# A change to a kernel

A Trainium2 kernel in Tile for eight cores. Each change is traced through the code before it is run; then its result is given, and at the end why.

## The inputs

From the reference program:

~~~python
D_MODEL = 1024
BATCH = 1
SEQ = 1024
DEPTH = 1
HEAD_DIM = 64
ATTN_HEADS = 8
ATTN_WIDTH = ATTN_HEADS * HEAD_DIM
ROPE_DIM = HEAD_DIM // 4
ROPE_THETA = 500000.0
DILATED_PATTERNS = ((128, 1), (512, 4), (2048, 16))
HG_HEADS = 4
HG_EXPAND = 128
HG_VDIM = 128
HG_KDIM = HG_HEADS * HG_EXPAND
HG_WIDTH = HG_HEADS * HG_VDIM
HG_CHUNK = 64
MIX_WIDTH = ATTN_WIDTH + HG_WIDTH
IN_SIZES = (ATTN_WIDTH, ATTN_WIDTH, ATTN_WIDTH, HG_KDIM, HG_KDIM, HG_WIDTH, HG_WIDTH)
IN_COLS = sum(IN_SIZES)
D_FF = 2816
EPS = 1e-6
NEG_INF = -1e30
kernel_name = 'hymba_longnet_hgrn2_macaron_block'
_drawn_inputs = setup_float32
def setup_float32(seed: int = 0) -> dict:
    key = jax.random.key(0)
    ks = jax.random.split(key, 20)
    f32 = jnp.float32
    def nrm(k, shape, fan_in):
        return jax.random.normal(k, shape, f32) * (fan_in ** -0.5)
    def gain(k, shape):
        return 1.0 + 0.02 * jax.random.normal(k, shape, f32)
    return {
        'x': jax.random.normal(ks[0], (BATCH, SEQ, D_MODEL), f32),
        'ffn1_norm': gain(ks[1], (DEPTH, D_MODEL)),
        'ffn1_w1': nrm(ks[2], (DEPTH, D_MODEL, D_FF), D_MODEL),
        'ffn1_w3': nrm(ks[3], (DEPTH, D_MODEL, D_FF), D_MODEL),
        'ffn1_w2': nrm(ks[4], (DEPTH, D_FF, D_MODEL), D_FF),
        'mix_norm': gain(ks[5], (DEPTH, D_MODEL)),
        'w_in': nrm(ks[6], (DEPTH, D_MODEL, IN_COLS), D_MODEL),
        'q_norm': gain(ks[7], (DEPTH, HEAD_DIM)),
        'k_norm': gain(ks[8], (DEPTH, HEAD_DIM)),
        'hg_lb_logits': 0.1 * jax.random.normal(ks[9], (DEPTH + 1, HG_KDIM), f32),
        'hg_out_norm': gain(ks[10], (DEPTH, HG_VDIM)),
        'w_out': nrm(ks[11], (DEPTH, MIX_WIDTH, D_MODEL), MIX_WIDTH),
        'ffn2_norm': gain(ks[12], (DEPTH, D_MODEL)),
        'ffn2_w1': nrm(ks[13], (DEPTH, D_MODEL, D_FF), D_MODEL),
        'ffn2_w3': nrm(ks[14], (DEPTH, D_MODEL, D_FF), D_MODEL),
        'ffn2_w2': nrm(ks[15], (DEPTH, D_FF, D_MODEL), D_FF),
    }
def setup_float32(seed=0):
    import zlib
    import numpy as np
    out = dict(_drawn_inputs(seed))
    spreads = {}
    factors = {'ffn1_norm': 5.018,
     'mix_norm': 3.17,
     'q_norm': 8.0,
     'k_norm': 8.0,
     'hg_out_norm': 6.46,
     'ffn2_norm': 7.812}
    for name, (base, spread) in spreads.items():
        noise = np.random.default_rng([zlib.crc32(name.encode()), seed]).standard_normal(out[name].shape)
        drawn = base * np.exp(spread * noise) if base else spread * noise
        out[name] = __import__('jax').numpy.asarray(drawn.astype(out[name].dtype))
    for name, factor in factors.items():
        out[name] = (out[name] * factor).astype(out[name].dtype)
    return out
def setup_inputs():
    return {k: jnp.asarray(v).astype(jnp.bfloat16) for k, v in setup_float32(0).items()}
~~~

## The kernel

This version passes the check below.

~~~python
import math
import ml_dtypes
import numpy as np
import concourse.bass as bass
import concourse.tile as tile
from concourse import mybir
from concourse.libnrt import PhysicalAddress, get_dma_mask_from_physical
from concourse.replica_groups import logical_to_physical_core_id
BF = mybir.dt.bfloat16
F32 = mybir.dt.float32
ALU = mybir.AluOpType
ACTF = mybir.ActivationFunctionType
GROUP = [list(range(8))]
EPS = 1e-6
S = 1024
D = 1024
FL = 1408
NJ = FL // 128
def input_shard_spec():
    return {
        "ffn1_w1": (None, None, "hbm"),
        "ffn1_w3": (None, None, "hbm"),
        "ffn1_w2": (None, "hbm", None),
        "ffn2_w1": (None, None, "hbm"),
        "ffn2_w3": (None, None, "hbm"),
        "ffn2_w2": (None, "hbm", None),
    }
def _constants():
    bf = ml_dtypes.bfloat16
    c = {}
    blk = np.kron(np.eye(2), np.ones((64, 64)))
    rot = np.zeros((128, 128), np.float32)
    for b in (0, 64):
        for i in range(8):
            rot[b + i + 8, b + i] = -1.0
            rot[b + i, b + i + 8] = 1.0
    s_, t_ = np.meshgrid(np.arange(128), np.arange(128), indexing="ij")
    mask = (s_ // 64 == t_ // 64) & (s_ <= t_)
    c["pack"] = np.concatenate([blk, rot, mask], axis=1).astype(bf)
    inv = np.float32(500000.0) ** (-np.arange(0, 16, 2, dtype=np.float32) / np.float32(16))
    ang = np.arange(S, dtype=np.float32)[None, :] * inv[:, None].astype(np.float32)
    c["rope"] = np.concatenate([np.concatenate([f(ang)] * 2) for f in (np.cos, np.sin)], axis=1).astype(np.float32)
    d = np.arange(128)[:, None] - (np.arange(S)[None, :] - 896)
    cnt = (
        ((d >= 0) & (d <= 128)).astype(np.float64)
        + ((d >= 0) & (d <= 512) & (d % 4 == 0))
        + ((d >= 0) & (d % 16 == 0))
    )
    c["logc"] = np.where(cnt > 0, np.log(np.maximum(cnt, 1)), -1e30).astype(bf)
    return c
def kernel(tc, ins, outs):
    nc = tc.nc
    out = outs[0]
    con = {k: nc.inline_tensor(v, name="c_" + k) for k, v in _constants().items()}
    with tc.sbuf_pool(name="sb", bufs=1) as sb, tc.sbuf_pool(name="wk", bufs=1) as wk, \
            tc.psum_pool(name="ps", bufs=1) as pp:
        with tc.manual_schedule(engines={mybir.EngineType.SP, mybir.EngineType.Pool}):
            _body(tc, nc, ins, out, con, sb, wk, pp)
def _body(tc, nc, ins, out, con, sb, wk, pp):
    mm, act, dve, pool = nc.tensor.matmul, nc.scalar.activation, nc.vector, nc.gpsimd
    cnt = [0]
    def nm(s):
        cnt[0] += 1
        return f"{s}{cnt[0]}"
    BANKS = {"bk": 3, "n": 1, "mx": 4}
    def psum(shape, tag, dt=F32):
        return pp.tile(shape, dt, name=nm(tag), tag=tag, bufs=BANKS[tag])
    def tmp(shape, dt, tag, bufs=1):
        return wk.tile(shape, dt, name=nm(tag), tag=tag, bufs=bufs)
    w_in = ins["w_in"]
    pid = nc.sync.partition_id()
    par = (pid // 2) * 2 + 1 - pid % 2
    head = pid // 2
    recvY = [sb.tile([128, 512], BF, name=f"recvY{c}") for c in range(2)]
    hA = [wk.tile([128, 8, 512], BF, name=f"hA{c}", tag=f"hA{c}", bufs=1) for c in range(2)]
    mr = [sb.tile([128, 8, 64], BF, name=f"mr{c}") for c in range(2)]
    h2 = [sb.tile([128, 2, 8, 64], BF, name=f"h2{c}") for c in range(2)]
    recvZ = [sb.tile([128, 512], BF, name=f"recvZ{c}") for c in range(2)]
    oT = [sb.tile([128, 8, 256], BF, name=f"oT{h}") for h in range(2)]
    PIECES = (((0, 512), (512, 512)), ((0, 256), (256, 256), (512, 256), (768, 256)))
    oAll = [nc.dram_tensor(f"oAll{o}", [8, 64, w], BF) for o, w in PIECES[0]]
    shared = [t[:] for t in recvY + hA + mr] + [t[:, 1] for t in h2] + [t[:] for t in recvZ]
    shared += [o[:, :, :] for o in oAll] + [t[:] for t in oT]
    nwr = sb.tile([32, 128], BF, name="nwr")
    ident = sb.tile([128, 128], BF, name="ident")
    pack = sb.tile([128, 3, 128], BF, name="pack")
    blk, rotT, mask = (pack[:, i] for i in range(3))
    rope = sb.tile([128, 2, S], F32, name="rope")
    cos, sin = rope[:, 0], rope[:, 1]
    logc = sb.tile([128, S], BF, name="logc")
    onesb = sb.tile([128, 128], BF, name="onesb")
    ones = sb.tile([128, 128], BF, name="ones")
    eps = sb.tile([128, 1], F32, name="eps")
    one1 = sb.tile([128, 1], F32, name="one1")
    nwa = sb.tile([8, 128], BF, name="nwa")
    nc.scalar.dma_start(out=nwa[:], in_=ins["ffn1_norm"][0].rearrange("(k p) -> k p", p=128))
    xo = tmp([128, 2, D], BF, "k4", 2)
    x3 = ins["x"][0].rearrange("(c r) d -> c r d", c=2)
    apid = nc.scalar.partition_id()
    apar = (apid // 2) * 2 + 1 - apid % 2
    nc.sync.dma_start(out=xo[:, 0], in_=x3[:, bass.ds(pid * 64, 64), :])
    nc.scalar.dma_start(out=xo[:, 1], in_=x3[:, bass.ds(apar * 64, 64), :])
    nc.scalar.preload_act_table_set("natural_log_exp_and_others")
    pool.memset(ident[:], 0.0)
    pool.affine_select(out=ident[:], in_=ident[:], compare_op=ALU.not_equal, fill=1.0, base=0,
                       pattern=[[-1, 128]], channel_multiplier=1)
    dve.memset(nwr[:], 0.0)
    dve.memset(ones[:], 1.0)
    dve.memset(onesb[:], 1.0)
    dve.memset(onesb[0:64], 0.0)
    dve.memset(eps[:], EPS)
    dve.memset(one1[:], 1.0)
    ahead = apid // 2
    nc.scalar.dma_start(out=nwr[25:27, :], in_=ins["hg_lb_logits"][:, bass.ds(ahead * 128, 128)])
    for i, n in ((1, "mix_norm"), (2, "ffn2_norm")):
        pool.dma_start(out=nwr[i * 8:(i + 1) * 8, :], in_=ins[n][0].rearrange("(k p) -> k p", p=128))
    pool.dma_start(out=nwr[24:25, 0:64], in_=ins["q_norm"][0:1, :])
    pool.dma_start(out=nwr[24:25, 64:128], in_=ins["k_norm"][0:1, :])
    pool.dma_start(out=nwr[27:28, :], in_=ins["hg_out_norm"][0:1, :])
    pool.dma_start(out=nwr[28:29, 0:64], in_=ins["hg_out_norm"][0:1, 64:128])
    pool.dma_start(out=nwr[28:29, 64:128], in_=ins["hg_out_norm"][0:1, 0:64])
    qT = sb.tile([128, S], BF, name="qT")
    kT = sb.tile([128, S], BF, name="kT")
    va = sb.tile([128, 8, 64], BF, name="va")
    ibd = sb.tile([128, 8, 2, 64], BF, name="ibd")
    itk = sb.tile([128, 8, 64], BF, name="itk")
    stf = [sb.tile([128, 9, 64], F32, name="stf0")] * 2
    pool.memset(ibd[:], 0.0)
    pool.memset(stf[0][:, 0], 0.0)
    pool.memset(rope[:, 0], 1.0)
    pool.memset(rope[:, 1], 0.0)
    ident2 = sb.tile([128, 128], BF, name="ident2")
    CB = ((0, 256), (256, 384), (640, 384), (1024, 384))
    FW = {1: {}, 2: {}}
    def load_up(n, bi):
        o, w = CB[bi]
        for nmw in ("w1", "w3"):
            t = wk.tile([128, 8, w], BF, name=nm(nmw), tag=f"{nmw}b{bi}", bufs=1)
            nc.sync.dma_start(
                out=t[:], in_=ins[f"ffn{n}_{nmw}"][0, :, o:o + w].rearrange("(k p) f -> p k f", p=128))
            for jj in range(w // 128):
                FW[n][nmw, o // 128 + jj] = t[:, :, jj * 128:(jj + 1) * 128]
    def load_down(n):
        w2 = wk.tile([128, NJ, D], BF, name=nm("w2"), tag="w2", bufs=1)
        for d0 in (0, 512):
            nc.sync.dma_start(
                out=w2[:, :, d0:d0 + 512],
                in_=ins[f"ffn{n}_w2"][0, :, d0:d0 + 512].rearrange("(j p) d -> p j d", p=128))
        FW[n]["w2"] = w2
    for bi in range(4):
        load_up(1, bi)
    load_down(1)
    def col_slice(t, lo, base, n):
        nc.sync.dma_start(out=t[:, :, lo:lo + n],
                          in_=w_in[0, :, bass.ds(base, n)].rearrange("(k p) f -> p k f", p=128))
    wqk = sb.tile([128, 8, 128], BF, name="wqk")
    whf = sb.tile([128, 8, 128], BF, name="whf")
    whq = sb.tile([128, 8, 128], BF, name="whq")
    wvi = sb.tile([128, 8, 128], BF, name="wvi")
    tick = sb.tile([1, 8], BF, name="tick")
    col_slice(wqk, 0, pid * 64, 64)
    col_slice(wqk, 64, pid * 64 + 512, 64)
    col_slice(whf, 0, head * 128 + 2048, 128)
    col_slice(whq, 0, head * 128 + 1536, 128)
    col_slice(wvi, 0, pid * 64 + 1024, 64)
    col_slice(wvi, 64, pid * 64 + 2560, 64)
    def after(i, ap):
        nc.sync.dma_start(out=tick[:, i:i + 1], in_=ap)
    nw = sb.tile([128, 32], F32, name="nw")
    na = sb.tile([128, 8], F32, name="na")
    xT = sb.tile([128, 8, 128], BF, name="xT")
    xw = tmp([128, 8, 256], BF, "k4", 2)
    sq1 = tmp([128, 8, 256], BF, "hx")
    nap = psum([128, 8], "n", BF)
    nc.tensor.transpose(nap[:], nwa[:], ident[0:8, 0:8])
    dve.tensor_copy(na[:], nap[:])
    for g in range(4):
        tp = psum([128, 2, 256], "bk", BF)
        for kk in range(2):
            for o in range(2):
                k = g * 2 + kk
                nc.tensor.transpose(tp[:, kk, o * 128:(o + 1) * 128], xo[:, o, k * 128:(k + 1) * 128], ident[:])
        for kk in range(2):
            k = g * 2 + kk
            dve.tensor_scalar(xw[:, k], tp[:, kk], na[:, k:k + 1], None, ALU.mult)
        act(sq1[:, g * 2:g * 2 + 2], tp[:], ACTF.Square)
        act(xT[:, g * 2:g * 2 + 2], tp[:, :, 0:128], ACTF.Copy)
    def rstd_from(ss, shape, n, rtag="nf"):
        r = tmp(shape, F32, rtag, 7 if rtag == "f512" else 3)
        act(r[:], ss, ACTF.Ln, scale=1.0 / n, bias=eps[0:shape[0]])
        act(r[:], r[:], ACTF.Exp, scale=-0.5)
        return r
    ssp = psum([128, 256], "n")
    for k in range(8):
        mm(ssp[:], ones[:], sq1[:, k], start=(k == 0), stop=(k == 7))
    hx = tmp([128, 8, 256], BF, "hx")
    r1 = rstd_from(ssp[:], [128, 256], D)
    for g in range(4):
        gs = slice(g * 2, g * 2 + 2)
        dve.tensor_tensor(hx[:, gs], xw[:, gs], r1[:].unsqueeze(1).to_broadcast([128, 2, 256]), ALU.mult)
    def sw1(h1, shape):
        xc = tmp(shape, F32, "sg", 4)
        e = tmp(shape, F32, "sg", 4)
        dve.tensor_scalar(xc[:], h1, -40.0, None, ALU.max)
        act(e[:], xc[:], ACTF.Exp, scale=-1.0)
        act(e[:], e[:], ACTF.Ln, bias=one1[:])
        act(e[:], e[:], ACTF.Exp, scale=-1.0)
        return xc, e
    def sw2(xc, e, h3, dst):
        dve.tensor_tensor(xc[:], xc[:], e[:], ALU.mult)
        dve.tensor_tensor(dst, xc[:], h3, ALU.mult)
    def swiglu(h1, h3, dst, shape):
        xc, e = sw1(h1, shape)
        sw2(xc, e, h3, dst)
    with tc.collective(replica_groups=GROUP, shared_outs=shared, sems=24) as cc:
        sems = list(cc.sems)
        def pair_send(dst, src):
            s_ = sems.pop()
            n = 0
            for arm in tc.SwitchCoreId([mybir.EngineType.Pool], n=128):
                pa = PhysicalAddress.from_phys(logical_to_physical_core_id(arm.logical ^ 1, arm.node_id_4))
                m = get_dma_mask_from_physical(arm.pa.phys, pa.phys)
                n = max(n, bin(m).count("1"))
                cc.remote_dma(dst, src, remote_sem=s_, pid=pa.pnc, routing_id=pa.rid, dma_engine_mask=m)
            cc.wait_inc(s_, n, acquire=[dst])
        def bcast(dst, src, repeat=None, rearrange=None):
            s_ = sems.pop()
            kw = {"repeat": repeat} if repeat else {"rearrange": rearrange}
            inc = cc.remote_dma_broadcast_einops(dst, src, remote_sem=s_, **kw)
            cc.wait_inc(s_, inc, acquire=[dst])
        a1 = tmp([128, NJ, 256], BF, "a")
        a1v = a1[:].rearrange("p j (o c t) -> p j c o t", o=2, c=2)
        xTv = xT[:].rearrange("p k (c t) -> p c k t", c=2)
        hxv = hx[:].rearrange("p k (o c t) -> p k c o t", o=2, c=2)
        def up1(j):
            src = xw if j < 2 else hx
            ph = psum([128, 2, 256], "mx" if j % 2 else "bk")
            for i, w in enumerate(("w1", "w3")):
                for k in range(8):
                    mm(ph[:, i], FW[1][w, j][:, k], src[:, k], start=(k == 0), stop=(k == 7))
            if j < 2:
                hr = tmp([128, 2, 256], F32, "nf", 3)
                dve.tensor_tensor(hr[:], ph[:], r1[:].unsqueeze(1).to_broadcast([128, 2, 256]), ALU.mult)
                ph = hr
            swiglu(ph[:, 0], ph[:, 1], a1[:, j], [128, 256])
        def up_mm(n, j0, j1, rhs, tag):
            ph = psum([128, j1 - j0, 2, 2, 64], tag)
            for jj in range(j1 - j0):
                for i, w in enumerate(("w1", "w3")):
                    for k in range(8):
                        mm(ph[:, jj, i], FW[n][w, j0 + jj][:, k], rhs(k), start=(k == 0), stop=(k == 7))
            return ph
        def up_chunk(n, j0, j1, rhs, dst, tag="bk"):
            nj = j1 - j0
            ph = up_mm(n, j0, j1, rhs, tag)
            swiglu(ph[:, :, 0], ph[:, :, 1], dst, [128, nj, 2, 64])
        for j in range(2):
            up1(j)
        nwp = psum([128, 32], "n", BF)
        nc.tensor.transpose(nwp[:], nwr[:], ident[0:32, 0:32])
        dve.tensor_copy(nw[:], nwp[:])
        qkw = sb.tile([128, 1], F32, name="qkw")
        dve.tensor_scalar(qkw[0:64], nw[0:64, 24:25], 0.125, None, ALU.mult)
        dve.tensor_copy(qkw[64:128], nw[64:128, 24:25])
        lbd = sb.tile([128, 4], F32, name="lbd")
        dve.tensor_tensor(lbd[:, 0:1], nw[:, 26:27], nw[:, 25:26], ALU.subtract)
        dve.tensor_scalar(lbd[:, 0:1], lbd[:, 0:1], 40.0, -40.0, ALU.min, ALU.max)
        act(lbd[:, 1:2], lbd[:, 0:1], ACTF.Exp, scale=-1.0)
        act(lbd[:, 1:2], lbd[:, 1:2], ACTF.Ln, bias=one1[:])
        dve.tensor_tensor(lbd[:, 2:3], lbd[:, 0:1], lbd[:, 1:2], ALU.add)
        lb = sb.tile([128, 1], F32, name="lb")
        lnk = sb.tile([128, 1], F32, name="lnk")
        act(lb[:], lbd[:, 2:3], ACTF.Exp, scale=-1.0)
        dve.tensor_scalar(lnk[:], lbd[:, 1:2], -1.0, None, ALU.mult)
        dve.tensor_scalar(ident2[:], ident[:], 2.0, None, ALU.mult)
        for j in range(2, 8):
            up1(j)
        JA = ((8, 10), (10, 11))
        def up1c(c):
            for j0, j1 in JA:
                up_chunk(1, j0, j1, lambda k: hxv[:, k, c], a1v[:, j0:j1, c], "mx")
        x1 = [sb.tile([128, 8, 64], F32, name=f"x1{c}") for c in range(2)]
        ysend = [tmp([128, 8, 64], BF, "b512", 7) for c in range(2)]
        def w2_part(c):
            ys = []
            for g in range(2):
                y = psum([128, 4, 2, 64], "bk")
                for d in range(4):
                    for j in range(NJ):
                        mm(y[:, d], FW[1]["w2"][:, j, (g * 4 + d) * 128:(g * 4 + d + 1) * 128], a1v[:, j, c],
                           start=(j == 0), stop=(j == NJ - 1))
                gs = slice(g * 4, g * 4 + 4)
                act(ysend[c][:, gs], y[:, :, 1], ACTF.Copy)
                dve.scalar_tensor_tensor(x1[c][:, gs], y[:, :, 0], 0.5, xTv[:, c, gs], ALU.mult, ALU.add)
            pair_send(recvY[c][:], ysend[c][:].rearrange("p k t -> p (k t)"))
        def norm_own(src, dst, wcol):
            xw_ = tmp([128, 8, 64], F32, "nf", 3)
            sq = tmp([128, 8, 64], BF, "nb", 4)
            act(sq[:], src, ACTF.Square)
            dve.tensor_tensor(xw_[:], src, nw[:, wcol:wcol + 8].unsqueeze(2).to_broadcast([128, 8, 64]), ALU.mult)
            ss = psum([128, 64], "n")
            for k in range(8):
                mm(ss[:], ones[:], sq[:, k], start=(k == 0), stop=(k == 7))
            r = rstd_from(ss[:], [128, 64], D)
            dve.tensor_tensor(dst, xw_[:], r[:].unsqueeze(1).to_broadcast([128, 8, 64]), ALU.mult)
        hS = [sb.tile([128, 8, 64], BF, name=f"hS{c}") for c in range(2)]
        def mixnorm(c):
            dve.scalar_tensor_tensor(x1[c][:], recvY[c][:].rearrange("p (k t) -> p k t", k=8), 0.5, x1[c][:],
                                     ALU.mult, ALU.add)
            norm_own(x1[c][:], hS[c][:], 8)
            bcast(hA[c][:], hS[c][:].rearrange("p k t -> p (k t)"), repeat="R p f -> S p R f")
        wg = [None, None]
        for i, w in enumerate(("w1", "w3")):
            wg[i] = wk.tile([128, 8, 256], BF, name=f"wg{i}", tag=f"{w}b0", bufs=1)
            nc.sync.dma_start(out=wg[i][:], in_=w_in[0, :, 3072 + 256 * i:3328 + 256 * i].rearrange(
                "(k p) f -> p k f", p=128))
        nc.sync.dma_start(out=pack[:], in_=con["pack"].rearrange("p (i m) -> p i m", i=3))
        for b in (0, 64):
            nc.sync.dma_start(out=rope[b:b + 16], in_=con["rope"].rearrange("p (i m) -> p i m", i=2))
        up1c(0)
        w2_part(0)
        mixnorm(0)
        up1c(1)
        w2_part(1)
        after(1, recvY[1][0:1, 0:1])
        nc.sync.dma_start(out=logc[:], in_=con["logc"][:, :])
        load_up(2, 0)
        gate = [sb.tile([128, 4, 2, 64], BF, name=f"gate{c}") for c in range(2)]
        H = slice(64, 128)
        def gate_part(c):
            pg = psum([128, 4, 64], "n")
            for h in range(4):
                for k in range(8):
                    mm(pg[:, h], wg[h // 2][:, k, (h % 2) * 128:(h % 2 + 1) * 128], hS[c][:, k], start=(k == 0), stop=(k == 7))
            xc = tmp([128, 4, 2, 64], F32, "nf", 3)
            e = tmp([128, 4, 2, 64], F32, "nf", 3)
            for s in range(2):
                dve.tensor_scalar(xc[H, :, s], pg[s * 64:(s + 1) * 64], -40.0, None, ALU.max)
            act(e[H], xc[H], ACTF.Exp, scale=-1.0)
            act(e[H], e[H], ACTF.Ln, bias=one1[H])
            act(e[H], e[H], ACTF.Exp, scale=-1.0)
            for s in range(2):
                hc = nw[H, 28 - s:29 - s]
                dve.scalar_tensor_tensor(gate[c][H, :, s], xc[H, :, s], hc, e[H, :, s], ALU.mult, ALU.mult)
        ms = [sb.tile([128, 8, 64], BF, name=f"ms{c}") for c in range(2)]
        def proj(c, w):
            p = psum([128, 512], "bk")
            hv = hA[c][:].rearrange("p r (k t) -> p k r t", k=8)
            for k in range(8):
                mm(p[:], w[:, k], hv[:, k], start=(k == 0), stop=(k == 7))
            return p
        st = [{}, {}]
        wo = [None, None]
        def load_wo(h):
            wo[h] = wk.tile([128, 8, 512], BF, name=f"wo{h}", tag=f"hA{h}", bufs=1)
            for q in range(2):
                nc.sync.dma_start(
                    out=wo[h][q * 64:q * 64 + 64],
                    in_=ins["w_out"][0, q * 512:q * 512 + 512, h * 512:h * 512 + 512].rearrange(
                        "(r p) d -> p r d", p=64))
        def qk_a(c):
            d = st[c]
            cs = slice(c * 512, (c + 1) * 512)
            p = proj(c, wqk)
            d["qw"] = tmp([128, 512], BF, "b512", 7)
            d["qsq"] = tmp([128, 512], BF, "b512", 7)
            act(d["qw"][:], p[:], ACTF.Copy, scale=qkw[:])
            act(d["qsq"][:], p[:], ACTF.Square)
            d["t1"] = tmp([128, 512], F32, "f512", 7)
            dve.scalar_tensor_tensor(d["t1"][:], p[:], qkw[:], cos[:, cs], ALU.mult, ALU.mult)
        def qk_b(c):
            d = st[c]
            cs = slice(c * 512, (c + 1) * 512)
            pss = psum([128, 512], "mx")
            mm(pss[:], blk, d["qsq"][:], start=True, stop=True)
            prt = psum([128, 512], "mx")
            mm(prt[:], rotT, d["qw"][:], start=True, stop=True)
            rs = rstd_from(pss[:], [128, 512], 64, "f512")
            t1 = d["t1"]
            t2 = tmp([128, 512], F32, "f512", 7)
            dve.tensor_tensor(t2[:], prt[:], sin[:, cs], ALU.mult)
            dve.tensor_tensor(t1[:], t1[:], t2[:], ALU.add)
            dve.tensor_tensor(t1[:], t1[:], rs[:], ALU.mult)
            act(kT[0:64, cs], t1[64:128], ACTF.Copy)
            dve.tensor_copy(qT[0:64, cs], t1[0:64])
            dve.tensor_copy(kT[64:128, cs], t1[64:128])
            dve.tensor_tensor(qT[64:128, cs], t1[0:64], qT[0:64, cs], ALU.subtract)
        def vi_a(c):
            p = proj(c, wvi)
            vi = st[c]["vi"] = tmp([128, 512], BF, "b512", 7)
            act(vi[:], p[:], ACTF.Copy)
        def vi_b(c):
            vi = st[c]["vi"]
            tp = psum([128, 4, 128], "mx", BF)
            for i in range(4):
                nc.tensor.transpose(tp[:, i], vi[:, i * 128:(i + 1) * 128], ident[:])
            ks = slice(c * 4, c * 4 + 4)
            dve.tensor_copy(va[:, ks], tp[:, :, 0:64])
            dve.tensor_copy(itk[:, ks], tp[:, :, 64:128])
            act(ibd[0:64, ks, 0], tp[0:64, :, 64:128], ACTF.Copy)
            act(ibd[64:128, ks, 1], tp[64:128, :, 64:128], ACTF.Copy)
        def hf_a(c):
            d = st[c]
            pf = proj(c, whf)
            xc = tmp([128, 512], F32, "f512", 7)
            l1 = d["l1"] = tmp([128, 512], F32, "f512", 7)
            l2 = d["l2"] = tmp([128, 512], F32, "f512", 7)
            dve.tensor_scalar(xc[:], pf[:], -40.0, None, ALU.max)
            act(l2[:], xc[:], ACTF.Exp, scale=-1.0)
            act(l1[:], l2[:], ACTF.Ln, bias=one1[:])
            act(l2[:], l2[:], ACTF.Ln, scale=lb[:], bias=one1[:])
            pool.tensor_tensor(xc[:], l1[:], xc[:], ALU.add)
            d["lx"] = xc
        def hq_a(c):
            d = st[c]
            pq = proj(c, whq)
            d["hq"] = tmp([128, 512], F32, "f512", 7)
            act(d["hq"][:], pq[:], ACTF.Copy)
        def hf_b(c):
            d = st[c]
            l1, l2, lx = d["l1"], d["l2"], d["lx"]
            G = tmp([128, 512], F32, "f512", 7)
            for i in range(8):
                s_ = slice(i * 64, (i + 1) * 64)
                dve.tensor_tensor_scan(G[:, s_], l2[:, s_], l1[:, s_], 0.0, ALU.add, ALU.subtract)
            dec = d["dec"] = tmp([128, 8], F32, "hdec", 2)
            Gv = G[:].rearrange("p (c t) -> p c t", t=64)
            act(l2[:], G[:], ACTF.Exp)
            act(dec[:], Gv[:, :, 63], ACTF.Exp)
            dve.tensor_tensor(lx[:], lx[:], G[:], ALU.add)
            kin = d["kin"] = tmp([128, 512], BF, "b512", 7)
            act(kin[:], lx[:], ACTF.Exp, scale=-1.0, bias=lnk[:])
            qd = d["qd"] = tmp([128, 512], BF, "b512", 7)
            dve.tensor_tensor(qd[:], d["hq"][:], l2[:], ALU.mult)
            kdec = d["kdec"] = tmp([128, 8, 64], BF, "b512", 7)
            dve.tensor_tensor(kdec[:], kin[:].rearrange("p (c t) -> p c t", t=64),
                              dec[:].unsqueeze(2).to_broadcast([128, 8, 64]), ALU.mult)
        def core1(c):
            d = st[c]
            kin, qd, kdec = d["kin"], d["qd"], d["kdec"]
            pa = psum([128, 4, 128], "mx")
            for i in range(4):
                mm(pa[:, i], kin[:, i * 128:(i + 1) * 128], qd[:, i * 128:(i + 1) * 128], start=True, stop=True)
            am = d["am"] = tmp([128, 4, 128], BF, "b512", 7)
            dve.tensor_tensor(am[:], pa[:], mask.unsqueeze(1).to_broadcast([128, 4, 128]), ALU.mult)
            pk = psum([128, 4, 128], "mx", BF)
            for i in range(4):
                nc.tensor.transpose(pk[:, i], kdec[:, 2 * i:2 * i + 2].rearrange("p c t -> p (c t)"), ident[:])
            kd = d["kd"] = tmp([128, 4, 128], BF, "b512", 7)
            act(kd[:], pk[:], ACTF.Copy)
        def core2(c):
            d = st[c]
            dec = d["dec"]
            pst = psum([128, 4, 2, 64], "mx")
            for i in range(4):
                mm(pst[:, i], d["kd"][:, i], ibd[:, c * 4 + i], start=True, stop=True)
            if c:
                dve.tensor_copy(stf[c][:, 0], stf[0][:, 8])
            for n in range(8):
                dve.scalar_tensor_tensor(stf[c][:, n + 1], stf[c][:, n], dec[:, n:n + 1],
                                         pst[:, n // 2, n % 2], ALU.mult, ALU.add)
            pv = d["pv"] = tmp([128, 8, 64], BF, "b512", 7)
            act(pv[:], stf[c][:, 0:8], ACTF.Copy)
        def core3(c):
            d = st[c]
            qd, pv = d["qd"], d["pv"]
            po = psum([64, 512], "mx")
            for i in range(4):
                mm(po[:, i * 128:(i + 1) * 128], itk[:, c * 4 + i], d["am"][:, i], start=True, stop=False,
                   skip_group_check=True)
                for n in (2 * i, 2 * i + 1):
                    t = slice(n * 64, n * 64 + 64)
                    mm(po[:, t], pv[:, n], qd[:, t], start=False, stop=True, skip_group_check=True)
            dve.tensor_copy(ms[c][64:128], po[:].rearrange("p (s t) -> p s t", t=64))
        def att_s(c, i):
            qt = c * 4 + i
            nk = (qt + 1) * 128
            T = tmp([128, 1024], F32, "k4", 2)
            m = tmp([128, 2], F32, "am", 2)
            lo = 896 - 128 * qt
            for h, n0 in enumerate(range(0, nk, 512)):
                n1 = min(nk, n0 + 512)
                pS = psum([128, 512], "mx")
                mm(pS[:, :n1 - n0], qT[:, qt * 128:(qt + 1) * 128], kT[:, n0:n1], start=True, stop=True)
                dve.tensor_tensor_reduce(T[:, n0:n1], pS[:, :n1 - n0], logc[:, lo + n0:lo + n1], 1.0,
                                         m[:, 0:1] if h else -1e30, ALU.add, ALU.max, accum_out=m[:, h:h + 1])
            m = m[:, 1:2] if nk > 512 else m[:, 0:1]
            dve.tensor_scalar(m, m, -1.0, None, ALU.mult)
            P = tmp([128, 1024], BF, "aP", 2)
            den = tmp([128, 1], F32, "ad", 2)
            act(P[:, :nk], T[:, :nk], ACTF.Exp, bias=m, accum_out=den[:])
            st[c]["P", i] = P, den
        def att_d(c, i):
            P, den = st[c]["P", i]
            dve.reciprocal(den[:], den[:])
            dg = st[c]["dg", i] = tmp([128, 128], BF, "adg", 2)
            dve.tensor_scalar(dg[:], ident[:], den[:], None, ALU.mult)
        def att_t(c, i):
            qt = c * 4 + i
            P, den = st[c]["P", i]
            dg = st[c]["dg", i]
            PT = st[c]["PT", i] = tmp([128, 8, 128], BF, "aPT", 2)
            for k0 in range(0, qt + 1, 4):
                k1 = min(qt + 1, k0 + 4)
                pt = psum([128, 4, 128], "mx")
                for k in range(k0, k1):
                    mm(pt[:, k - k0], P[:, k * 128:(k + 1) * 128], dg[:], start=True, stop=True)
                if k0:
                    act(PT[:, k0:k1], pt[:, :k1 - k0], ACTF.Copy)
                else:
                    dve.tensor_copy(PT[:, k0:k1], pt[:, :k1 - k0])
        def att_v(c, i):
            qt = c * 4 + i
            PT = st[c]["PT", i]
            po = psum([64, 2, 64], "mx")
            for k in range(qt + 1):
                mm(po[:].rearrange("p s t -> p (s t)"), va[:, k], PT[:, k], start=(k == 0), stop=(k == qt))
            act(ms[c][0:64, 2 * i:2 * i + 2], po[:], ACTF.Copy)
        x2 = x1
        x2bt = tmp([128, 2, 8, 128], BF, "hx")
        x2b = [x2bt[:, c] for c in range(2)]
        for c in range(2):
            pool.memset(x2b[c][:, :, 64:128], 0.0)
        def a2a(c):
            bcast(mr[c][:], ms[c][:], rearrange="R p S f -> S p R f")
        def own_a1(c):
            d = st[c]
            rec = mr[c][H].rearrange("p (h s) t -> p h s t", s=2)
            rsq = d["rsq"] = tmp([128, 4, 2, 64], BF, "nb", 4)
            act(rsq[:], mr[c][:].rearrange("p (h s) t -> p h s t", s=2), ACTF.Square)
            mg = d["mg"] = tmp([128, 4, 2, 64], F32, "nf", 3)
            dve.tensor_tensor(mg[H], rec, gate[c][H], ALU.mult)
            mx = d["mx"] = tmp([128, 8, 64], BF, "nb", 4)
            act(mx[0:64], mr[c][0:64], ACTF.Copy)
        def own_a2(c):
            d = st[c]
            rsq, mg, mx = d["rsq"], d["mg"], d["mx"]
            ss = psum([128, 4, 64], "n")
            for s in range(2):
                mm(ss[:], onesb[:], rsq[:, :, s], start=(s == 0), stop=(s == 1))
            rr = rstd_from(ss[:], [128, 4, 64], 128)
            dve.tensor_tensor(mx[H].rearrange("p (h s) t -> p h s t", s=2), mg[H],
                              rr[H].unsqueeze(2).to_broadcast([64, 4, 2, 64]), ALU.mult)
        def own_a(c):
            own_a1(c)
            own_a2(c)
        def own_b(c):
            mx = st[c]["mx"]
            xw2 = tmp([128, 8, 64], F32, "nf", 3)
            sq = tmp([128, 8, 64], BF, "nb", 4)
            for g in range(2):
                gs = slice(g * 4, g * 4 + 4)
                po = psum([128, 4, 64], "mx")
                for d in range(4):
                    for r in range(8):
                        mm(po[:, d], wo[g][:, r, d * 128:(d + 1) * 128], mx[:, r],
                           start=(r == 0), stop=(r == 7))
                dve.tensor_tensor(x2[c][:, gs], po[:], x1[c][:, gs], ALU.add)
                act(sq[:, gs], x2[c][:, gs], ACTF.Square)
                dve.tensor_tensor(xw2[:, gs], x2[c][:, gs],
                                  nw[:, 16 + g * 4:20 + g * 4].unsqueeze(2).to_broadcast([128, 4, 64]), ALU.mult)
            st[c]["own"] = xw2, sq
        def own_c(c):
            xw2, sq = st[c]["own"]
            ss = psum([128, 64], "n")
            for k in range(8):
                mm(ss[:], ones[:], sq[:, k], start=(k == 0), stop=(k == 7))
            r = rstd_from(ss[:], [128, 64], D)
            dve.tensor_tensor(h2[c][:, 0], xw2[:], r[:].unsqueeze(1).to_broadcast([128, 8, 64]), ALU.mult)
            pair_send(h2[c][:, 1], h2[c][:, 0])
            pool.tensor_copy(x2b[c][:, :, 0:64], x2[c][:])
        a2t = tmp([128, 2, NJ, 2, 64], BF, "a")
        a2 = [a2t[:, c] for c in range(2)]
        def up2(c, u):
            j0, j1 = 2 * u, min(NJ, 2 * u + 2)
            up_chunk(2, j0, j1, lambda k: h2[c][:, :, k], a2[c][:, j0:j1])
        def down2(c, pi, j0=0, j1=NJ):
            o, w = PIECES[c][pi]
            if j0 == 0:
                pz = psum([128, w], "bk")
                for d in range(w // 128):
                    mm(pz[:, d * 128:(d + 1) * 128], x2b[c][:, o // 128 + d], ident2[:], start=(d == 0), stop=True,
                       skip_group_check=True)
            else:
                pz = st[c]["pz", pi]
            for j in range(j0, j1):
                mm(pz[:], a2[c][:, j].rearrange("p o t -> p (o t)"), FW[2]["w2"][:, j, o:o + w],
                   start=False, stop=(j == NJ - 1), skip_group_check=True)
            st[c]["pz", pi] = pz
        def down2_ev(c, pi):
            o, w = PIECES[c][pi]
            pz = st[c]["pz", pi]
            zs = tmp([128, w], BF, "ob", 3)
            act(zs[64:128], pz[64:128], ACTF.Copy, scale=0.5)
            zp = slice(64 * (o // 512), 64 * (o // 512) + 64)
            rz = recvZ[c][zp, o % 512:o % 512 + w]
            pair_send(rz, zs[64:128])
            st[c]["pz", pi] = pz, rz
        def down2_fin(c, pi):
            o, w = PIECES[c][pi]
            pz, rz = st[c]["pz", pi]
            op = slice((pi % 2) * 64, (pi % 2) * 64 + 64) if c else slice(0, 64)
            ob = tmp([128, w], BF, "ob", 3)
            zo = tmp([128, w], F32, "nf", 3)
            zp = slice(64 * (o // 512), 64 * (o // 512) + 64)
            dve.tensor_scalar(zo[zp], pz[0:64], 0.5, None, ALU.mult)
            dve.tensor_tensor(ob[op], zo[zp], rz, ALU.add)
            rows = out[0, c * 512:(c + 1) * 512, o:o + w]
            if c:
                dst = oT[pi // 2][op]
                bcast(dst, ob[op], repeat="R p f -> S p R f")
                nc.sync.dma_start(out=rows.rearrange("(r p) d -> p r d", p=64), in_=dst)
            else:
                dst = oAll[pi]
                bcast(dst[:, :, :], ob[op], repeat="R p f -> S R p f")
                nc.sync.dma_start(out=rows.rearrange("(r p) d -> r p d", p=64), in_=dst[:, :, :])
        gate_part(0)
        qk_a(0)
        mixnorm(1)
        hf_a(0)
        qk_b(0)
        hq_a(0)
        gate_part(1)
        hf_b(0)
        vi_a(0)
        after(2, hA[1][0:1, 0, 0:1])
        load_wo(0)
        load_up(2, 1)
        load_up(2, 2)
        load_up(2, 3)
        att_s(0, 0)
        att_s(0, 1)
        qk_a(1)
        vi_b(0)
        core1(0)
        att_d(0, 0)
        hf_a(1)
        att_t(0, 0)
        core2(0)
        qk_b(1)
        att_d(0, 1)
        att_t(0, 1)
        att_s(0, 2)
        hq_a(1)
        att_v(0, 0)
        att_v(0, 1)
        att_s(0, 3)
        att_d(0, 2)
        core3(0)
        vi_a(1)
        load_wo(1)
        att_t(0, 2)
        att_d(0, 3)
        att_t(0, 3)
        att_v(0, 2)
        att_v(0, 3)
        a2a(0)
        after(3, mr[0][0:1, 0, 0:1])
        load_down(2)
        own_a(0)
        own_b(0)
        own_c(0)
        hf_b(1)
        att_s(1, 0)
        vi_b(1)
        core1(1)
        att_d(1, 0)
        att_s(1, 1)
        att_t(1, 0)
        core2(1)
        att_v(1, 0)
        att_d(1, 1)
        att_s(1, 2)
        att_t(1, 1)
        core3(1)
        att_v(1, 1)
        att_d(1, 2)
        att_s(1, 3)
        att_t(1, 2)
        att_v(1, 2)
        att_d(1, 3)
        att_t(1, 3)
        att_v(1, 3)
        a2a(1)
        def up2_mm(c, u):
            j0, j1 = 2 * u, min(NJ, 2 * u + 2)
            st[c]["ph", u] = up_mm(2, j0, j1, lambda k: h2[c][:, :, k], "bk")
        def up2_s1(c, u):
            ph = st[c]["ph", u]
            st[c]["sw", u] = sw1(ph[:, :, 0], [128, min(2, NJ - 2 * u), 2, 64])
        def up2_s2(c, u):
            xc, e = st[c]["sw", u]
            sw2(xc, e, st[c]["ph", u][:, :, 1], a2[c][:, 2 * u:min(NJ, 2 * u + 2)])
        for u in range(4):
            up2(0, u)
        with tc.manual_schedule(engines={mybir.EngineType.PE, mybir.EngineType.Activation, mybir.EngineType.DVE}):
            up2_mm(0, 4)
            own_a1(1)
            up2_s1(0, 4)
            own_a2(1)
            up2_s2(0, 4)
            up2_mm(0, 5)
            up2_s1(0, 5)
            down2(0, 0, 0, 8)
            own_b(1)
            up2_s2(0, 5)
            down2(0, 0, 8, NJ)
            own_c(1)
            down2_ev(0, 0)
            down2(0, 1)
            down2_ev(0, 1)
            down2_fin(0, 0)
            down2_fin(0, 1)
        for u in range(6):
            up2(1, u)
        down2(1, 0)
        down2_ev(1, 0)
        down2(1, 1)
        down2_ev(1, 1)
        down2_fin(1, 0)
        down2(1, 2)
        down2_fin(1, 1)
        down2_ev(1, 2)
        down2(1, 3)
        down2_fin(1, 2)
        down2_ev(1, 3)
        down2_fin(1, 3)
~~~

## The check

Each version is built for the chip and then run in the instruction-level simulator with its race detector on. The run must end, and the outputs must be finite and agree with the reference within bounds. A version can fail by a data race, a semaphore race, a deadlock, NaN or inf, wrong values, a read of memory that it has not written, or a refusal by the build. The simulator fills memory that was never written with NaN and refuses most reads of bytes that still belong to an earlier tile. Tile gives a tile its slot at its first write; tiles of one tag take their slots in the order in which the code first writes them, while other ready work may be reordered; a deadlock over slots is found when the kernel is built.

## Change 1, to the kernel above

~~~diff
--- before.py
+++ after.py
@@ -276,55 +276,56 @@
         for j in range(2, 8):
             up1(j)
         JA = ((8, 10), (10, 11))
-        def up1c(c):
-            for j0, j1 in JA:
-                up_chunk(1, j0, j1, lambda k: hxv[:, k, c], a1v[:, j0:j1, c], "mx")
         x1 = [sb.tile([128, 8, 64], F32, name=f"x1{c}") for c in range(2)]
         ysend = [tmp([128, 8, 64], BF, "b512", 7) for c in range(2)]
-        def w2_part(c):
-            ys = []
-            for g in range(2):
-                y = psum([128, 4, 2, 64], "bk")
-                for d in range(4):
-                    for j in range(NJ):
-                        mm(y[:, d], FW[1]["w2"][:, j, (g * 4 + d) * 128:(g * 4 + d + 1) * 128], a1v[:, j, c],
-                           start=(j == 0), stop=(j == NJ - 1))
-                gs = slice(g * 4, g * 4 + 4)
-                act(ysend[c][:, gs], y[:, :, 1], ACTF.Copy)
-                dve.scalar_tensor_tensor(x1[c][:, gs], y[:, :, 0], 0.5, xTv[:, c, gs], ALU.mult, ALU.add)
+        st = [{}, {}]
+        def up1c_mm(c):
+            st[c]["up"] = [up_mm(1, j0, j1, lambda k: hxv[:, k, c], "mx") for j0, j1 in JA]
+        def up1c_s1(c):
+            st[c]["us"] = [sw1(ph[:, :, 0], [128, j1 - j0, 2, 64]) for ph, (j0, j1) in zip(st[c]["up"], JA)]
+        def up1c_s2(c):
+            for (xc, e), ph, (j0, j1) in zip(st[c]["us"], st[c]["up"], JA):
+                sw2(xc, e, ph[:, :, 1], a1v[:, j0:j1, c])
+        def w2_mm(c, g, j0, j1):
+            if j0 == 0:
+                st[c]["y", g] = psum([128, 4, 2, 64], "bk")
+            y = st[c]["y", g]
+            for d in range(4):
+                for j in range(j0, j1):
+                    mm(y[:, d], FW[1]["w2"][:, j, (g * 4 + d) * 128:(g * 4 + d + 1) * 128], a1v[:, j, c],
+                       start=(j == 0 and d == 0), stop=(j == NJ - 1), skip_group_check=True)
+        def w2_ev(c, g):
+            y = st[c]["y", g]
+            gs = slice(g * 4, g * 4 + 4)
+            act(ysend[c][:, gs], y[:, :, 1], ACTF.Copy)
+            dve.scalar_tensor_tensor(x1[c][:, gs], y[:, :, 0], 0.5, xTv[:, c, gs], ALU.mult, ALU.add)
+        def y_send(c):
             pair_send(recvY[c][:], ysend[c][:].rearrange("p k t -> p (k t)"))
-        def norm_own(src, dst, wcol):
-            xw_ = tmp([128, 8, 64], F32, "nf", 3)
-            sq = tmp([128, 8, 64], BF, "nb", 4)
-            act(sq[:], src, ACTF.Square)
-            dve.tensor_tensor(xw_[:], src, nw[:, wcol:wcol + 8].unsqueeze(2).to_broadcast([128, 8, 64]), ALU.mult)
-            ss = psum([128, 64], "n")
-            for k in range(8):
-                mm(ss[:], ones[:], sq[:, k], start=(k == 0), stop=(k == 7))
-            r = rstd_from(ss[:], [128, 64], D)
-            dve.tensor_tensor(dst, xw_[:], r[:].unsqueeze(1).to_broadcast([128, 8, 64]), ALU.mult)
         hS = [sb.tile([128, 8, 64], BF, name=f"hS{c}") for c in range(2)]
-        def mixnorm(c):
+        def mn1(c):
             dve.scalar_tensor_tensor(x1[c][:], recvY[c][:].rearrange("p (k t) -> p k t", k=8), 0.5, x1[c][:],
                                      ALU.mult, ALU.add)
-            norm_own(x1[c][:], hS[c][:], 8)
+            sq = st[c]["nsq"] = tmp([128, 8, 64], BF, "nb", 4)
+            act(sq[:], x1[c][:], ACTF.Square)
+            xw_ = st[c]["nxw"] = tmp([128, 8, 64], F32, "nf", 3)
+            dve.tensor_tensor(xw_[:], x1[c][:], nw[:, 8:16].unsqueeze(2).to_broadcast([128, 8, 64]), ALU.mult)
+        def mn_ss(c):
+            ss = st[c]["nss"] = psum([128, 64], "n")
+            for k in range(8):
+                mm(ss[:], ones[:], st[c]["nsq"][:, k], start=(k == 0), stop=(k == 7))
+        def mn2(c):
+            r = rstd_from(st[c]["nss"][:], [128, 64], D)
+            dve.tensor_tensor(hS[c][:], st[c]["nxw"][:], r[:].unsqueeze(1).to_broadcast([128, 8, 64]), ALU.mult)
             bcast(hA[c][:], hS[c][:].rearrange("p k t -> p (k t)"), repeat="R p f -> S p R f")
-        wg = [None, None]
-        for i, w in enumerate(("w1", "w3")):
-            wg[i] = wk.tile([128, 8, 256], BF, name=f"wg{i}", tag=f"{w}b0", bufs=1)
-            nc.sync.dma_start(out=wg[i][:], in_=w_in[0, :, 3072 + 256 * i:3328 + 256 * i].rearrange(
-                "(k p) f -> p k f", p=128))
         nc.sync.dma_start(out=pack[:], in_=con["pack"].rearrange("p (i m) -> p i m", i=3))
         for b in (0, 64):
             nc.sync.dma_start(out=rope[b:b + 16], in_=con["rope"].rearrange("p (i m) -> p i m", i=2))
-        up1c(0)
-        w2_part(0)
-        mixnorm(0)
-        up1c(1)
-        w2_part(1)
-        after(1, recvY[1][0:1, 0:1])
-        nc.sync.dma_start(out=logc[:], in_=con["logc"][:, :])
-        load_up(2, 0)
+        wg = [None, None]
+        def load_wg():
+            for i, w in enumerate(("w1", "w3")):
+                wg[i] = wk.tile([128, 8, 256], BF, name=f"wg{i}", tag=f"{w}b0", bufs=1)
+                nc.sync.dma_start(out=wg[i][:], in_=w_in[0, :, 3072 + 256 * i:3328 + 256 * i].rearrange(
+                    "(k p) f -> p k f", p=128))
         gate = [sb.tile([128, 4, 2, 64], BF, name=f"gate{c}") for c in range(2)]
         H = slice(64, 128)
         def gate_part(c):
@@ -349,7 +350,6 @@
             for k in range(8):
                 mm(p[:], w[:, k], hv[:, k], start=(k == 0), stop=(k == 7))
             return p
-        st = [{}, {}]
         wo = [None, None]
         def load_wo(h):
             wo[h] = wk.tile([128, 8, 512], BF, name=f"wo{h}", tag=f"hA{h}", bufs=1)
@@ -361,20 +361,25 @@
         def qk_a(c):
             d = st[c]
             cs = slice(c * 512, (c + 1) * 512)
-            p = proj(c, wqk)
+            p = d.get("pqk") or proj(c, wqk)
             d["qw"] = tmp([128, 512], BF, "b512", 7)
             d["qsq"] = tmp([128, 512], BF, "b512", 7)
             act(d["qw"][:], p[:], ACTF.Copy, scale=qkw[:])
             act(d["qsq"][:], p[:], ACTF.Square)
             d["t1"] = tmp([128, 512], F32, "f512", 7)
             dve.scalar_tensor_tensor(d["t1"][:], p[:], qkw[:], cos[:, cs], ALU.mult, ALU.mult)
+        def qk_mm(c):
+            d = st[c]
+            pss = d["pss"] = psum([128, 512], "mx")
+            mm(pss[:], blk, d["qsq"][:], start=True, stop=True)
+            prt = d["prt"] = psum([128, 512], "mx")
+            mm(prt[:], rotT, d["qw"][:], start=True, stop=True)
         def qk_b(c):
             d = st[c]
             cs = slice(c * 512, (c + 1) * 512)
-            pss = psum([128, 512], "mx")
-            mm(pss[:], blk, d["qsq"][:], start=True, stop=True)
-            prt = psum([128, 512], "mx")
-            mm(prt[:], rotT, d["qw"][:], start=True, stop=True)
+            if "pss" not in d:
+                qk_mm(c)
+            pss, prt = d["pss"], d["prt"]
             rs = rstd_from(pss[:], [128, 512], 64, "f512")
             t1 = d["t1"]
             t2 = tmp([128, 512], F32, "f512", 7)
@@ -401,7 +406,7 @@
             act(ibd[64:128, ks, 1], tp[64:128, :, 64:128], ACTF.Copy)
         def hf_a(c):
             d = st[c]
-            pf = proj(c, whf)
+            pf = d.get("phf") or proj(c, whf)
             xc = tmp([128, 512], F32, "f512", 7)
             l1 = d["l1"] = tmp([128, 512], F32, "f512", 7)
             l2 = d["l2"] = tmp([128, 512], F32, "f512", 7)
@@ -614,16 +619,49 @@
                 dst = oAll[pi]
                 bcast(dst[:, :, :], ob[op], repeat="R p f -> S R p f")
                 nc.sync.dma_start(out=rows.rearrange("(r p) d -> r p d", p=64), in_=dst[:, :, :])
+        with tc.manual_schedule(engines={mybir.EngineType.PE, mybir.EngineType.Activation, mybir.EngineType.DVE}):
+            up1c_mm(0)
+            up1c_s1(0)
+            w2_mm(0, 0, 0, 8)
+            w2_mm(0, 1, 0, 8)
+            up1c_s2(0)
+            w2_mm(0, 0, 8, NJ)
+            w2_ev(0, 0)
+            w2_mm(0, 1, 8, NJ)
+            w2_ev(0, 1)
+            y_send(0)
+            up1c_mm(1)
+            up1c_s1(1)
+            w2_mm(1, 0, 0, 8)
+            mn1(0)
+            up1c_s2(1)
+            mn_ss(0)
+            w2_mm(1, 1, 0, 8)
+            mn2(0)
+            w2_mm(1, 0, 8, NJ)
+            w2_ev(1, 0)
+            w2_mm(1, 1, 8, NJ)
+            w2_ev(1, 1)
+            y_send(1)
+            after(1, recvY[1][0:1, 0:1])
+            load_wg()
+            st[0]["pqk"] = proj(0, wqk)
+            qk_a(0)
+            st[0]["phf"] = proj(0, whf)
+            mn1(1)
+            mn_ss(1)
+            qk_mm(0)
+            mn2(1)
+            hf_a(0)
+            hq_a(0)
+            vi_a(0)
+            qk_b(0)
+            after(2, hA[1][0:1, 0, 0:1])
+            nc.sync.dma_start(out=logc[:], in_=con["logc"][:, :])
         gate_part(0)
-        qk_a(0)
-        mixnorm(1)
-        hf_a(0)
-        qk_b(0)
-        hq_a(0)
         gate_part(1)
         hf_b(0)
-        vi_a(0)
-        after(2, hA[1][0:1, 0, 0:1])
+        load_up(2, 0)
         load_wo(0)
         load_up(2, 1)
         load_up(2, 2)
~~~

### Trace

1. Hunks in the diff's order.
   - `up1c` is split into `up1c_mm`, `up1c_s1` and `up1c_s2` (tags "mx", "sg", tile `a1`).
   - `w2_part` becomes `w2_mm`, `w2_ev` and `y_send` ("bk", "b512", `x1`, `recvY`). Its start flag changes and the j range is cut at 8.
   - `norm_own` and `mixnorm` become `mn1`, `mn_ss` and `mn2` ("nb", "nf", "n").
   - The `wg` loads become `load_wg`. `st` is defined earlier.
   - The calls to `up1c`, `w2_part` and `mixnorm(0)`, with `after(1…)`, the `logc` load and `load_up(2, 0)`, leave their old place.
   - `qk_a` and `hf_a` take a projection made earlier through `d.get(...) or`. `qk_b` gets its matmuls from `qk_mm`.
   - A block in fixed order on PE, Activation and DVE is added before `gate_part(0)`. `load_up(2, 0)` now follows `hf_b(0)`.

2. `w2_mm`: does `start=(j == 0 and d == 0)` spoil sums? `y` is [128,4,2,64] F32, 512 words, one 2 KiB bank.
   - d=0, j=0 starts: the Trainium skill's PSUM page says this clears the bits of the whole bank on the written quadrants, here all four.
   - d=0, j=1..7 add. d=1, j=0 has no start, finds clear bits and overwrites, then adds. d=2 and d=3 do the same.
   - The second call, j=8..10, adds on set bits. The old per-d start, with j cut at 8, is gone, so no later start clears a sum.
   - PE is in fixed order, and `y` for g=0 and g=1 are separate "bk" tiles. The values hold.

3. Who writes `a1v` before it is read? j=0..7 come from `up1`. j=8..10 come from `up1c_s2(c)`, placed before `w2_mm(c, g, 8, NJ)` for both c. The shape `ph[:, :, 0]` is [128,nj,2,64], equal to the `sw1` shape and to `a1v[:, j0:j1, c]`.

4. "sg" has four slots. `up1c_s1` takes xc,e for (8,10) and xc,e for (10,11): exactly four at once, all freed by `up1c_s2(c)`. `up1c_s1(1)` stands after `up1c_s2(0)` on DVE. Earlier `up1` tiles are freed by their own `sw2`, which needs nothing from the block. No circle.

5. "bk", three slots: y00, y01, y10 take three. y11 needs `w2_ev(0, 0)`, pqk needs `w2_ev(0, 1)`, phf needs `w2_ev(1, 0)`, the hq projection needs `w2_ev(1, 1)`, and the vi projection needs the readers in `qk_a(0)`. Each release is written earlier than its taker and none waits on a later PE instruction.
   "mx", four slots: two tiles per `up1c_mm`, then pss and prt; the c=0 pair is free after `up1c_s2(0)`.
   "n", one slot: nss of c=0 is freed by the Ln in `mn2(0)`, before `mn_ss(1)`; pg of `gate_part(0)` follows `mn2(1)`.

6. Is there a circle through Pool? Pool keeps code order. The lines `x2bt = tmp([128, 2, 8, 128], BF, "hx")` and `pool.memset(x2b[c][:, :, 64:128], 0.0)` stand before the new block, while `up1c_mm` in it still reads `hx` through `hxv`. "hx" has one slot.
   - So the memset, now ahead of `y_send(0)` on Pool, must wait for the last read of `hx`, in `up1c_mm(1)`.
   - Does `up1c_mm(1)` wait for Pool? On PE it follows `w2_mm(0, 1, 8, NJ)`, which needs `up1c_s2(0)` on DVE, which needs `up1c_s1(0)`. None reads `recvY` or `hA`.
   - Its two "mx" tiles can use slots freed by `up1` or `up1c_s2(0)`.
   - The first DVE or Activation instruction needing Pool is in `mn1(0)`, written after `up1c_s1(1)`, and PE needs nothing from it until `mn_ss(0)`, after `up1c_mm(1)`.
   So the memset is merely late, and `y_send(0)` with it.

7. Does the memset overwrite `hx` before those reads? The slot is given at the first write, after a release that depends on every accessor of the older tile, including ones written later in the code. The base has this form in `load_up(2, 0)`, which was written before `gate_part` read `wg` in the same slot. The reads of `hx` come first.

8. Pool from there: `y_send(0)` and its wait, the broadcast of `mn2(0)` and its wait, `y_send(1)`, the broadcast of `mn2(1)`, then the add in `hf_a(0)`. Popping of `sems` keeps the order Y0, A0, Y1, A1, and the number of pops is unchanged.
   Across cores, every core sends Y0 without needing a peer's data, and A0 needs only Y0. Y1 waits behind A0 on all cores alike. `w2_ev(1, …)` follows `mn2(0)` on DVE and Activation, which needs only Y0. No circle.

9. SP order: pack, rope, `after(1…)`, `load_wg`, `after(2…)`, `logc`, `load_up(2, 0)`, `load_wo(0)`. While `after(2…)` waits for A1, does A1 need anything behind it? `mn2(1)` needs Y1 and `mn_ss(1)`. PE before it runs `proj(0, wqk)` and `proj(0, whf)`, whose weights were queued far earlier. `qk_mm` needs `blk` and `rotT`, and `qk_a` needs `cos`; pack and rope lie ahead of `after(1…)`. `logc` is first read in `att_s`.
   `load_up(2, 0)` waits for both `gate_part` calls, which need `wg` (ahead of it), `hS` and `nw`. `load_wo(0)` waits for the four projections of c=0.

10. SBUF tags.
   - "f512", seven slots: t1, xc, l1, l2, hq, rs, t2 make seven; G in `hf_b(0)` is the eighth, after `qk_b(0)` frees t1, rs and t2.
   - "b512", seven slots: ysend0, ysend1, qw, qsq, vi, kin, qd; kdec takes a slot freed by a send or by `qk_mm(0)`.
   - For `am` in `core1(0)`, vi, kin, qd, kdec, qw1 and qsq1 may hold six, and `vi_b(0)` frees vi first.
   - "nf", three slots: nxw and r for each c, the first pair freed in `mn2(0)` before `mn1(1)`. "nb" takes one tile per c of four.
   No tag grows in shape.

11. Names. `norm_own`, `mixnorm`, `w2_part` and `up1c` have no caller left. `load_wg` fills the list before `gate_part` is called. `qk_b(1)` finds no "pss" and calls `qk_mm(1)`. `d.get("pqk") or proj` rests on a tile object counting as true; its class is not printed, and a false value would only repeat the projection into another "bk" tile. `x1` is written by `w2_ev`, then updated in `mn1`, with `nw[:, 8:16]` written well before.

12. No fault was found on any traced path. The riskiest new access is the write of `x2b` into the slot of `hx` ahead of `y_send(0)` in Pool order. It closes because `up1c_mm(1)` precedes `mn_ss(0)` on PE and needs nothing from Pool. Next is the single start per bank, closed by the whole-bank clear. The forecast is a pass; the remaining doubt is the builder's handling of the late slot release.

Verdict before the run: it passes the check (chance of passing: 83 in 100).

### Result

The version passed the check.

## Why change 1 passed

A near version read memory that it had not written, or went out of bounds:

~~~text
concourse.bass_interp.WorkerFailure: Worker process crashed during simulation: 1 (exit code 1), 2 (exit code 1), 3 (exit code 1), 4 (exit code 1), 5 (exit code 1), 6 (exit code 1), 7 (exit code 1), 8 (exit code 1)
Worker 1 raised RuntimeError: Attempt to read data for sbuf tensor recvY1_108 (id: 7) accessed memory that's uninitialized
(The other workers' errors are in this exception's `raised`, and on stderr.)
~~~

From that version to this one:

~~~diff
--- before.py
+++ after.py
@@ -321,12 +321,10 @@
         for b in (0, 64):
             nc.sync.dma_start(out=rope[b:b + 16], in_=con["rope"].rearrange("p (i m) -> p i m", i=2))
-        after(1, recvY[1][0:1, 0:1])
         wg = [None, None]
-        for i, w in enumerate(("w1", "w3")):
-            wg[i] = wk.tile([128, 8, 256], BF, name=f"wg{i}", tag=f"{w}b0", bufs=1)
-            nc.sync.dma_start(out=wg[i][:], in_=w_in[0, :, 3072 + 256 * i:3328 + 256 * i].rearrange(
-                "(k p) f -> p k f", p=128))
-        after(2, hA[1][0:1, 0, 0:1])
-        nc.sync.dma_start(out=logc[:], in_=con["logc"][:, :])
+        def load_wg():
+            for i, w in enumerate(("w1", "w3")):
+                wg[i] = wk.tile([128, 8, 256], BF, name=f"wg{i}", tag=f"{w}b0", bufs=1)
+                nc.sync.dma_start(out=wg[i][:], in_=w_in[0, :, 3072 + 256 * i:3328 + 256 * i].rearrange(
+                    "(k p) f -> p k f", p=128))
         gate = [sb.tile([128, 4, 2, 64], BF, name=f"gate{c}") for c in range(2)]
         H = slice(64, 128)
@@ -646,4 +644,6 @@
             w2_ev(1, 1)
             y_send(1)
+            after(1, recvY[1][0:1, 0:1])
+            load_wg()
             st[0]["pqk"] = proj(0, wqk)
             qk_a(0)
@@ -657,4 +657,6 @@
             vi_a(0)
             qk_b(0)
+            after(2, hA[1][0:1, 0, 0:1])
+            nc.sync.dma_start(out=logc[:], in_=con["logc"][:, :])
         gate_part(0)
         gate_part(1)
~~~

The line that could most easily have broken it is `after(1, recvY[1][0:1, 0:1])`, a DMA on SP that reads a buffer the pair core fills. By the settled tool facts, `cc.wait_inc(s_, n, acquire=[dst])` executes nothing by default and makes later, not earlier, reads and writes of `dst` wait for the count. So the read must stand after the send in the code. Here it does: `y_send(1)` comes directly before `after(1, ...)`, and `mn2(1)`, which holds the broadcast into `hA[1]`, comes before `after(2, hA[1][0:1, 0, 0:1])`.

In the near version both reads stood beside the `pack` and `rope` loads, ahead of the calls that send. Nothing then made SP wait. The run reports uninitialized `recvY1`. The message names no instruction, but the only other reader of `recvY[1]`, `mn1(1)`, is the same in both versions and stands after `y_send(1)`, so `after(1, ...)` is the read that the repair moved behind the send. The same early place for `hA[1]` is a second such read, which the printed message does not report. In the kernel before the change, `w2_part(1)` before `after(1, ...)` and `mixnorm(1)` before `after(2, ...)` gave the same protection.

The single start per bank also holds. The PSUM page has it clear the bits of the whole bank, and `start=(j == 0 and d == 0)` occurs once per `y`.

On a chip. No chip run of this version is shown, and a pass in the simulator leaves that open.

The trace in hindsight. Step 9 came nearest: it lists the SP order and says "`after(2…)` waits for A1", but takes that wait for granted and never compares either read's place with its send. Step 12 ranks other risks first.

Step 8 is false in "`y_send(0)` and its wait, the broadcast of `mn2(0)` and its wait": by the settled facts, these `wait_inc` calls put no wait on Pool. The peers' counts bind the reads of `recvY` and `hA`, so the absence of a circle still follows.

Step 11 left the truth value of a tile object as a guess. The pass settles the late slot release for `hx` in the simulator; it does not show which branch of `or` ran.

To carry over. When DMAs that read peer-filled buffers, such as `after(...)`, are moved, check that each still stands in the code after the send whose `wait_inc` acquires that buffer, since only later reads wait for the count.
